# A change to a kernel

A Trainium2 kernel in raw Bass. Each change is traced through the code before it is run; then its result is given, and at the end why.

## The inputs

From the reference program:

~~~python
D_MODEL = 1024
BATCH = 1
SEQ = 1024
DEPTH = 1
HEAD_DIM = 64
A_HEADS = 8
A_KV = 2
A_REP = A_HEADS // A_KV
A_WINDOW = 128
A_BLOCK = 128
B_HEADS = 8
B_KV = 2
B_REP = B_HEADS // B_KV
CMP_LEN = 32
CMP_STRIDE = 16
CMP_HIDDEN = 256
SEL_BLOCK = 64
SEL_TOPN = 16
SEL_Q_CHUNK = 64
B_WINDOW = 512
B_WIN_BLOCK = 128
N_BUCKETS = 32
MAX_EXACT = 16
MAX_DIST = 128
TOTAL_HEADS = A_HEADS + B_HEADS
N_GROUPS = 4
EXPERTS_PER_GROUP = 8
N_EXPERTS = N_GROUPS * EXPERTS_PER_GROUP
TOP_K_IN_GROUP = 2
EXPERT_FF = 512
MOE_BLOCK = 128
RMS_EPS = 1e-5
NEG = -1e30
FORCE = 1e9
A_QW = A_HEADS * HEAD_DIM
A_KVW = A_KV * HEAD_DIM
B_QW = B_HEADS * HEAD_DIM
B_KVW = B_KV * HEAD_DIM
IN_SIZES = (A_QW, A_KVW, A_KVW, B_QW, B_KVW, B_KVW, B_KVW, B_KVW, B_KVW, B_KVW, 3 * B_HEADS, 2 * D_MODEL)
IN_COLS = sum(IN_SIZES)
kernel_name = "hybrid_swa_sink_nsa_hier_moe"
_drawn_inputs = setup_inputs
def setup_inputs(seed: int = 0) -> dict:
    key = jax.random.key(seed)
    keys = iter(jax.random.split(key, 24))
    nrm = lambda shape, scale: jax.random.normal(next(keys), shape, jnp.float32) * scale
    L = DEPTH
    return {
        "x": nrm((BATCH, SEQ, D_MODEL), 1.0),
        "rel_bias": nrm((N_BUCKETS, TOTAL_HEADS), 0.5),
        "norm_mix": 1.0 + nrm((L, D_MODEL), 0.1),
        "w_in": nrm((L, D_MODEL, IN_COLS), D_MODEL ** -0.5),
        "a_sinks": nrm((L, A_HEADS), 0.5),
        "cmp_pos_k": nrm((L, CMP_LEN, HEAD_DIM), 0.5),
        "cmp_w1_k": nrm((L, CMP_LEN * HEAD_DIM, CMP_HIDDEN), (CMP_LEN * HEAD_DIM) ** -0.5),
        "cmp_w2_k": nrm((L, CMP_HIDDEN, HEAD_DIM), CMP_HIDDEN ** -0.5),
        "cmp_pos_v": nrm((L, CMP_LEN, HEAD_DIM), 0.5),
        "cmp_w1_v": nrm((L, CMP_LEN * HEAD_DIM, CMP_HIDDEN), (CMP_LEN * HEAD_DIM) ** -0.5),
        "cmp_w2_v": nrm((L, CMP_HIDDEN, HEAD_DIM), CMP_HIDDEN ** -0.5),
        "w_br_a": nrm((L, A_QW, D_MODEL), A_QW ** -0.5),
        "w_br_b": nrm((L, B_QW, D_MODEL), B_QW ** -0.5),
        "w_out": nrm((L, D_MODEL, D_MODEL), D_MODEL ** -0.5),
        "norm_ffn": 1.0 + nrm((L, D_MODEL), 0.1),
        "w_group": nrm((L, D_MODEL, N_GROUPS), D_MODEL ** -0.5),
        "b_group": nrm((L, N_GROUPS), 0.01),
        "w_expert": nrm((L, D_MODEL, N_EXPERTS), D_MODEL ** -0.5),
        "b_expert": nrm((L, N_EXPERTS), 0.01),
        "w1": nrm((L, N_EXPERTS, D_MODEL, EXPERT_FF), D_MODEL ** -0.5),
        "w3": nrm((L, N_EXPERTS, D_MODEL, EXPERT_FF), D_MODEL ** -0.5),
        "w2": nrm((L, N_EXPERTS, EXPERT_FF, D_MODEL), EXPERT_FF ** -0.5),
        "norm_final": 1.0 + nrm((D_MODEL,), 0.1),
    }
def setup_inputs(seed=0):
    import zlib
    import numpy as np
    out = dict(_drawn_inputs(seed))
    spreads = {}
    factors = {'a_sinks': 6.97, 'b_group': 3.968, 'b_expert': 4.384}
    for name, (base, spread) in spreads.items():
        noise = np.random.default_rng([zlib.crc32(name.encode()), seed]).standard_normal(out[name].shape)
        drawn = base * np.exp(spread * noise) if base else spread * noise
        out[name] = __import__('jax').numpy.asarray(drawn.astype(out[name].dtype))
    for name, factor in factors.items():
        out[name] = (out[name] * factor).astype(out[name].dtype)
    return out
~~~

## The kernel

This version passes the check below. Parts that the changes do not touch are left out, as marked.

~~~python
from contextlib import ExitStack
import numpy as np
import concourse.bass as bass
from concourse import mybir
F32 = mybir.dt.float32
BF16 = mybir.dt.bfloat16
I32 = mybir.dt.int32
ALU = mybir.AluOpType
ACT = mybir.ActivationFunctionType
X = mybir.AxisListType.X
P = 128
SEQ = 1024
D = 1024
DH = 64
REP = 4
WIN_BLOCKS = 4
NB = 63
NE = 32
NG = 4
EPG = NE // NG
FF = 512
TT = SEQ // P
KT = D // P
SLOTS = 64
MAXB = NE + 2 * SEQ // SLOTS
EPS = 1e-5
NEG = -1e30
SC = DH ** -0.5
GELU_C = 0.7978845608028654
AQ, AK, AV, BQ, BKC, BVC, BKS, BVS, BKW, BVW, BG, MG = 0, 512, 640, 768, 1280, 1408, 1536, 1664, 1792, 1920, 2048, 2072
VG_W = 3 * P + 24
RV = 384
# ... lines 33 to 46 left out
def attention_units():
    units = []
    for i in range(TT):
        units += [(i, "A", r, list(range(max(0, i - 1), i + 1))) for r in range(REP)]
        units += [(i, "C", 0, [0])]
        both = [REP * g + r for r in range(REP) for g in range(2)]
        units += [(i, "W", h, list(range(max(0, i - WIN_BLOCKS), i + 1))) for h in both]
        units += [(i, "S", h, list(range(i + 1))) for h in both]
    return units
def build(nc, t, out):
    ctx = ExitStack()
    def sb(name, shape, dt=F32):
        return ctx.enter_context(nc.sbuf_tensor(name, shape, dt))
    def sem(name):
        return ctx.enter_context(nc.semaphore(name))
    def scratch(name, shape):
        return nc.dram_tensor(name, shape, F32, kind="Internal").ap()
    rvec_d = scratch("rvec_d", (16, P, RV))
    h2_d = scratch("h2_d", (SEQ, D))
    rows_d = scratch("rows_d", ((MAXB + 1) * SLOTS, D))
    gates_d = scratch("gates_d", (KT, P, 2, SEQ))
    WA = sb("WA", [P, 24576])
    BA = sb("BA", [P, 25600])
    def wa(a, b, pat=None, /, **kw):
        v = WA[:, a:b]
        return v.rearrange(pat, **kw) if pat else v
    def ba(a, b, pat=None, /, **kw):
        v = BA[:, a:b]
        return v.rearrange(pat, **kw) if pat else v
# ... lines 76 to 97 left out
    PB = ba(22528, 25600, "p (b n) -> p b n", b=3)
# ... lines 99 to 105 left out
    junk = ba(23552, 24576)
    ident = sb("ident", [P, P])
    tri = sb("tri", [P, P], BF16)
    ones = sb("ones", [P, P], BF16)
# ... lines 110 to 112 left out
    pos = sb("pos", [P, 2, 16])
    w2c = sb("w2c", [P, 2, 2, DH])
    kcz = sb("kcz", [P, P])
    vcz = sb("vcz", [P, P])
# ... lines 117 to 133 left out
    PS = ctx.enter_context(nc.psum_tensor("PS", [P, 8, 512], F32))
    names = """small_in gT_in x_in0 x_in1 x_in2 x_in3 x_in4 x_in5 x_in6 x_in7 const_ready std_done xs_ready xT_ps hnT_done
# ... lines 136 to 139 left out
        hn2_done h2T_ps h2T_done log_ps log_done zero_done routed scattered wr_in
        we0 we1 we2 we3 we4 we5 we6 we7 we8 x_blk x_tr xT_evac mm1 mm3 tanh_done hid_done hT_ps hT_done y_ps y_evac y_st
        g_in0 g_in1 fin_in0 fin_in1 fin_in2 fin_in3 fin_in4 fin_in5 fin_in6 fin_in7 g_in2 g_in3 g_in4 g_in5 g_in6 g_in7 comb_std comb_done out_st0 out_st1 act_step h2_st0 h2_st1 gate_in gw_in0 gw_in1 gst0 gst1 hu_done loop_left gelu_arg tanh_gates nsink_done comb_sum gfin_in assigned route_arg route_exp route_ps masks_ready tables y_free""".split()
    S = {n: sem(n) for n in names}
# ... lines 144 to 151 left out
    NBLK = len(blocks)
    jobs = [(name, c, hf) for c, (name, _, _) in enumerate(blocks) for hf in range(2)]
    jobs = [jobs[0], jobs[2], jobs[1], jobs[3]] + [("vg", 0, i) for i in range(TT)] + jobs[4:]
    job_of = {c: j for j, (name, c, h) in enumerate(jobs) if name != "vg" and h == 1}
    units = attention_units()
    NU = len(units)
# ... lines 158 to 172 left out
    def unit_cost(u):
        return 0.9 + 0.0025 * P * len(u[3]) * (2 if u[1] == "A" else 1)
    NGT = 4 * KT
    ZPARTS = 8
# ... lines 177 to 179 left out
    for n, u in enumerate(units):
        spent += unit_cost(u)
        want = NGT * KT if n >= NU - 5 else min(NGT * KT, int(NGT * KT * spent / whole))
        here = []
        while step_no < want and (not here or step_no % KT or n == NU - 5):
            here.append(step_no)
            step_no += 1
# ... lines 187 to 190 left out
    def groups_before(n, parity):
        return (n + 1 - parity) // 2
# ... lines 193 to 196 left out
    th = ba(9728, 9984)
    hu = ba(9984, 10240)
    hv = ba(10240, 10496)
    hT = ba(10496, 10752, "p (j n) -> p j n", j=2)
    ysb = ba(10752, 11264)
    fin_h = ba(12288, 20480, "p (t n) -> p t n", t=TT)
# ... lines 203 to 208 left out
    W3 = [at(o + 4096, o + 8192, "p (k n) -> p k n", k=KT) for at, o in slot_at]
    W2 = [at(o + 8192, o + 12288, "p (k n) -> p k n", k=4) for at, o in slot_at]
    NW = len(slot_at)
    hot = WA[0:32, 8192:8960].rearrange("p (w n) -> p w n", w=2)
# ... lines 213 to 232 left out
    junk2 = ba(24576, 25600)
    def load_expert(sp, e, par, used=None):
        for j, (name, dst, k) in enumerate((("w1", W1, KT), ("w3", W3, KT), ("w2", W2, 4))):
            if used is not None:
                sp.wait_ge(S[("mm1", "mm3", "y_ps")[j]], used)
            order = "e (k p) n -> e p k n" if name == "w2" else "e (p k) n -> e p k n"
            src = t[name].rearrange(order, p=P)[bass.ds(e, 1)].rearrange("e p k n -> (e p) k n")
            sp.dma_start(dst[par][:, :, :], src).then_inc(S[f"we{3 * par + j}"], 16)
    def store_out(sp, i):
        sp.wait_ge(S["comb_done"], i + 1)
        sp.dma_start(out.rearrange("b t n -> (b t) n")[P * i:P * i + P, :], fin_o[:, i % 2, :]).then_inc(S[f"out_st{i % 2}"], 16)
    SMALL = [(tab[:, :], t["rel_bias"]),
# ... lines 245 to 250 left out
    NSMALL = len(SMALL)
    lgs = sb("lgs", [P, TT, NG + NE])
    def evacuate(eng, name, c, h, bank, copy):
        ps = PS[:, bank, :]
        tk = 512 * h
        if name in ("kc", "vc"):
            w = "kv".index(name[0])
            cut = 1 if h == 0 else 0
            for g in range(2):
                src = ps[DH * g:DH * g + DH, :]
                yield copy(c2[0:DH, w, g, tk:tk + 512], src)
                yield copy(c2[DH:P, w, g, tk - 1 + cut:tk + 511], src[:, cut:512])
        elif name in ("ka", "ks", "kw"):
            yield copy(kz[:, "asw".index(name[1]), tk:tk + 512], ps)
# ... lines 265 to 271 left out
    def group_copies(n):
        u, members = groups[n]
        i, br, h, kbs = units[u]
        ps = PS[:, 4 + n % 2, :].rearrange("p (m t) -> p m t", t=P)
        if br == "C":
            return [(pcT[:, :, :], ps)]
        if br == "A":
            return [(pT[:, SLOT0["A"] + kb, :, h, :], ps[:, 2 * kb:2 * kb + 2, :]) for kb in range(len(kbs))]
        g, r, kb0 = h // REP, h % REP, members[0][1]
        s = SLOT0[br] + kb0
        return [(pT[:, s:s + len(members), g, r, :], ps[:, 0:len(members), :])]
    def slot_free(eng, n):
        i, br = units[groups[n][0]][:2]
        if i >= 1:
            eng.wait_ge(S["pv_done"], pv_order.index((i - 1, br)) + 1)
    @block.sync
    def _(sp):
        x_k = t["x"].rearrange("b (t p) n -> (b t) p n", p=P)
        def block_weights(c):
            for j in range(2):
                sp.dma_start(ws[:, c % 6, :, 64 * j:64 * j + 64],
                             w_in_k[:, :, blocks[c][1 + j]:blocks[c][1 + j] + 64]).then_inc(S[f"w_in{c % 6}"], 16)
# ... lines 294 to 322 left out
        def gate_weights(wi):
            dt, j = wi // 2, wi % 2
            sp.dma_start(gw[:, j, :, :], w_in_k[:, :, MG + D * j + P * dt:MG + D * j + P * dt + P]) \
                .then_inc(S[f"gw_in{j}"], 16)
# ... lines 327 to 331 left out
        for n in range(NGT):
            dt, j, hf = n // 4, n // 2 % 2, n % 2
            sp.wait_ge(S["gate_act"], n + 1)
            sp.dma_start(gates_d[dt, :, j, 512 * hf:512 * hf + 512], gst[:, n % 2, :]).then_inc(S[f"gst{n % 2}"], 16)
            if hf == 1 and n // 2 + 2 < 2 * KT:
                gate_weights(n // 2 + 2)
            if n < ZPARTS:
# ... lines 339 to 344 left out
        for dt in range(KT):
# ... lines 346 to 349 left out
            for j in range(2):
                for g in range(2):
                    sp.dma_start(wbr[DH * g:DH * g + DH, b, 4 * j:4 * j + 4, :],
                                 wbr_d[j][g, :, :, P * dt:P * dt + P]).then_inc(S[f"m_in{b}"], 16)
            sp.dma_start(gin[:, b, :, :], gates_d[dt]).then_inc(S[f"m_in{b}"], 16)
# ... lines 355 to 377 left out
        sp.wait_ge(S["routed"], 1)
        def reload(e, par):
            used = sp.value_load(starts_i[0:1, bass.ds(e - NW + 1, 1)], min_val=1, max_val=MAXB)
            load_expert(sp, e, par, used)
        with sp.Fori(1, NE // NW) as e3:
            for par in range(NW):
                reload(e3 * NW + par, par)
        for e in range(NE - NE % NW, NE):
            reload(e, e % NW)
# ... lines 387 to 395 left out
    def _(pe):
        def evacuated(j):
            if j >= 4:
                pe.wait_ge(S["proj_act" if j % 2 == 0 else "proj_dve"], (j - 4) // 2 + 1)
        pe.wait_ge(S["const_ready"], 1)
        def turn_tokens(i):
            pe.wait_ge(S["xs_ready"], i + 1)
            if i >= 2:
                pe.wait_ge(S["hnT_done"], i - 1)
            for k in range(KT):
                mm = pe.transpose(PS[:, 4 + 2 * (i % 2) + k // 4, P * (k % 4):P * (k % 4) + P],
                                  xs[:, i % 2, P * k:P * k + P], ident[:, :])
            mm.then_inc(S["xT_ps"], 1)
        for i in range(4):
            turn_tokens(i)
        def hidden(w):
            pe.wait_ge(S["xblk_done"], w + 1)
            pe.wait_ge(S[f"w1_in{w}"], 16)
            for ht in range(2):
                for l in range(16):
                    mm = pe.matmul(PS[:, 6 + w, 126 * ht:126 * ht + 126], w1c[:, l, P * ht:P * ht + P],
                                   xblk[:, l, :, :], start=(l == 0), stop=(l == 15))
            mm.then_inc(S["hid_ps"], 1)
        for j, (name, c, h) in enumerate(jobs):
# ... lines 420 to 444 left out
            if j == 19:
                pe.wait_ge(S["gelu_dve"], 1)
                for ht in range(2):
                    mm = pe.matmul(PS[0:DH, 4, 0:126], w2c[:, 0, ht, :], gel[:, 2, 126 * ht:126 * ht + 126],
                                   start=(ht == 0), stop=(ht == 1))
                mm.then_inc(S["cmp_ps"], 1)
            if j == 21:
                hidden(1)
            if j == 27:
                pe.wait_ge(S["gelu_dve"], 2)
                for g in range(2):
                    for ht in range(2):
                        mm = pe.matmul(PS[0:NB, 5, DH * g:DH * g + DH],
                                       gel[:, 2, 126 * ht + NB * g:126 * ht + NB * g + NB],
                                       w2c[:, 1, ht, :], start=(ht == 0), stop=(ht == 1))
                mm.then_inc(S["cmp_ps"], 1)
        def scores(u):
# ... lines 462 to 467 left out
            if u == 0:
                pe.wait_ge(S["proj_act"], len(jobs) // 2)
                pe.wait_ge(S["proj_dve"], len(jobs) // 2)
                pe.wait_ge(S["cmp_done"], 2)
            q = slice(P * i, P * i + P)
            if br == "A":
                for g in range(2):
                    rows = slice(DH * g, DH * g + DH)
                    mm = pe.matmul(PS[:, b0 + g, 0:n], qa[rows, h, q], kz[rows, 0, k0:k0 + n], start=True, stop=True)
                mm.then_inc(S["s_ready"], 1)
# ... lines 478 to 481 left out
            else:
                w = 1 if br == "S" else 2
                for a in range(0, n, 512):
                    e = min(n, a + 512)
                    for g in range(2):
                        rows, bank = slice(DH * g, DH * g + DH), 2 * ((u + g) % 2) + a // 512
                        mm = pe.matmul(PS[:, bank, 0:e - a], qb[rows, h, q], kz[rows, w, k0 + a:k0 + e],
                                       start=True, stop=True)
                        if e == n:
                            mm.then_inc(S["s_ready"], 1)
        def turn(u):
            i, br, h, kbs = units[u]
            pe.wait_ge(S["scaled"], u + 1)
            for n in range(first_group[u], first_group[u + 1]):
                if n >= 2:
                    pe.wait_ge(S["evac_act" if n % 2 == 0 else "evac_dve"], n // 2)
                for m, (g, kb) in enumerate(groups[n][1]):
# ... lines 499 to 502 left out
                    else:
                        src = PB[:, u % 3, P * kb:P * kb + P]
                    mm = pe.transpose(PS[:, 4 + n % 2, P * m:P * m + P], src, ident[:, :])
                mm.then_inc(S["t_done"], 1)
        def values(i, br):
# ... lines 508 to 511 left out
            kbs = units[m][3]
            if br == "A" and i >= 1:
                pe.wait_ge(S["o_evac"], 2 * i)
            if br == "C":
# ... lines 516 to 518 left out
            else:
                bank, w = 7, "ASW".index(br)
                for n, kb in enumerate(kbs):
                    for g in range(2):
                        mm = pe.matmul(PS[DH * g:DH * g + DH, bank, :], v_sb[:, w, kb, DH * g:DH * g + DH],
                                       pT[:, SLOT0[br] + n, g, :, :], start=(br == "A" and n == 0),
                                       stop=(br != "A" or n == len(kbs) - 1), skip_group_check=True)
            mm.then_inc(S["pv_done"], 1)
        def gate_step(step):
            n, k = step // KT, step % KT
            dt, j, hf = n // 4, n // 2 % 2, n % 2
            if k == 0:
                if n >= 1:
                    pe.wait_ge(S["gate_act"], n)
                if hf == 0:
                    pe.wait_ge(S[f"gw_in{j}"], 16 * (dt + 1))
            mm = pe.matmul(PS[:, 6, :], gw[:, j, k, :], hnT[:, k, 512 * hf:512 * hf + 512],
                           start=(k == 0), stop=(k == KT - 1))
            if k == KT - 1:
                mm.then_inc(S["gate_in"], 1)
        for n in range(NU + 3):
            if n < NU:
                if units[n][1] in "AC" or units[n][2] < REP:
                    scores(n)
                for step in steps_at[n]:
                    gate_step(step)
            if 2 <= n < NU + 2:
                turn(n - 2)
            if n >= 3 and (n - 3) == last_of[units[n - 3][:2]]:
                values(*units[n - 3][:2])
        for dt in range(KT):
            for hf in range(2):
                pi = 2 * dt + hf
                b0 = 2 * (pi % 4)
                if pi == 0:
                    pe.wait_ge(S["o_evac"], 2 * TT)
                    pe.wait_ge(S["gate_act"], NGT)
                if pi >= 4:
                    pe.wait_ge(S["merge_dve"], pi - 3)
                if hf == 0:
                    pe.wait_ge(S[f"m_in{dt % 2}"], 80 * (dt // 2 + 1))
                sl = slice(512 * hf, 512 * hf + 512)
                for j, o in enumerate((qa, qb)):
                    for r in range(REP):
                        mm = pe.matmul(PS[:, b0 + j, :], wbr[:, dt % 2, 4 * j + r, :], o[:, r, sl],
                                       start=(r == 0), stop=(r == REP - 1))
                mm.then_inc(S["merge_ps"], 1)
        def turn_normed(i):
            pe.wait_ge(S["hn2_done"], i + 1)
            if i >= 1:
                pe.wait_ge(S["h2T_done"], i)
            for k in range(KT):
                mm = pe.transpose(PS[:, 4 + k // 4, P * (k % 4):P * (k % 4) + P], mT[:, i, k, :], ident[:, :])
            mm.then_inc(S["h2T_ps"], 1)
        def router(i):
            pe.wait_ge(S["h2T_done"], i + 1)
            if i == 0:
                pe.wait_ge(S["wr_in"], 64)
            if i >= 1:
                pe.wait_ge(S["log_done"], i)
            for k in range(KT):
                mm = pe.matmul(PS[:, 6, 0:96], h2T[:, i % 2, k, :], wr[:, k, :], start=(k == 0), stop=(k == KT - 1))
            mm.then_inc(S["log_ps"], 1)
        pe.wait_ge(S["wout_in"], 16)
        pe.wait_ge(S["merge_dve"], 2 * KT)
        for i in range(TT + 1):
            if i < TT:
                if i >= 2:
                    pe.wait_ge(S["h2_done"], i - 1)
                for n in range(2):
                    for k in range(KT):
                        mm = pe.matmul(PS[:, 2 * (i % 2) + n, :], mT[:, i, k, :], wout[:, k, 512 * n:512 * n + 512],
                                       start=(k == 0), stop=(k == KT - 1))
                    if n == 0 and i >= 1:
                        turn_normed(i - 1)
                mm.then_inc(S["out_ps"], 1)
            else:
                turn_normed(i - 1)
            if i >= 1:
                router(i - 1)
        pe.wait_ge(S["assigned"], 1)
        pe.matmul(PS[:, 0, 0:256], tri[:, :], assign[:, :], start=True, stop=True)
        pe.matmul(PS[:, 1, 0:256], ones[:, :], assign[:, :], start=True, stop=True).then_inc(S["route_ps"], 1)
        def turn_rows():
            for c in range(4):
                mm = pe.transpose(PS[:, 7, P * c:P * c + P], xin[:, P * c:P * c + P], ident[:, :])
            mm.then_inc(S["x_tr"], 1)
        pe.wait_ge(S["routed"], 1)
        pe.wait_ge(S["x_blk"], 32)
        turn_rows()
        def expert(e, nth, par):
            lo = pe.value_load(starts_i[0:1, bass.ds(e, 1)], min_val=0, max_val=MAXB)
            hi = pe.value_load(starts_i[0:1, bass.ds(e + 1, 1)], min_val=1, max_val=MAXB)
            landed = pe.snap(nth * 16)
            with pe.Fori(lo, hi) as b:
                rows_in = pe.snap(b * 32 + 64)
                pe.wait_ge(S["xT_evac"], b + 1)
                for bank, w in ((0, W1), (1, W3)):
                    pe.wait_ge(S[f"we{3 * par + bank}"], landed)
                    for k in range(KT):
                        for h in range(2):
                            mm = pe.matmul(PS[DH * h:DH * h + DH, bank, 0:256], xT[:, k, :],
                                           w[par][:, k, 256 * h:256 * h + 256], start=(k == 0), stop=(k == KT - 1))
                    mm.then_inc(S["mm1" if bank == 0 else "mm3"], 1)
                pe.wait_ge(S["hid_done"], b + 1)
                for j in range(2):
                    mm = pe.transpose(PS[:, 2, P * j:P * j + P], hv[:, P * j:P * j + P], ident[:, :])
                mm.then_inc(S["hT_ps"], 1)
                pe.wait_ge(S["x_blk"], rows_in)
                turn_rows()
                pe.wait_ge(S["hT_done"], b + 1)
                pe.wait_ge(S[f"we{3 * par + 2}"], landed)
                for f in range(4):
                    for n in range(2):
                        mm = pe.matmul(PS[DH * n:DH * n + DH, 3, :], hT[:, f % 2, SLOTS * (f // 2):SLOTS * (f // 2) + SLOTS],
                                       W2[par][:, f, 512 * n:512 * n + 512], start=(f == 0), stop=(f == 3))
                mm.then_inc(S["y_ps"], 1)
        with pe.Fori(0, NE // NW) as e3:
            for par in range(NW):
                expert(e3 * NW + par, e3 + 1, par)
        for e in range(NE - NE % NW, NE):
            expert(e, e // NW + 1, e % NW)
    @block.scalar
    def _(act):
        act.dma_start(gT[:, :], t["norm_mix"].rearrange("(k p) -> p k", p=P), allow_slow_non_contiguous=True) \
            .then_inc(S["gT_in"], 16)
        act.wait_ge(S["const_ready"], 1)
        for i in range(TT):
            act.wait_ge(S[f"x_in{i}"], 16)
            nc.scalar.activation(xsq, xt[i], ACT.Square, accum_out=stat[:, 0, i:i + 1]).then_inc(S["act_step"], 1)
            act.wait_ge(S["act_step"], i + 1)
            nc.scalar.activation(stat[:, 1, i:i + 1], stat[:, 0, i:i + 1], ACT.Sqrt, bias=eps_t[:, :],
                                 scale=1.0 / D).then_inc(S["std_done"], 1)
        for j, (name, c, h) in enumerate(jobs):
            if j % 2 == 0:
                act.wait_ge(S["proj_ps"], j + 1)
                for ins in evacuate(act, name, c, h, j % 4, nc.scalar.copy):
                    last = ins
                last.then_inc(S["proj_act"], 1)
            if j in (15, 23):
                w = 0 if j == 15 else 1
                act.wait_ge(S["gelu_arg"], w + 1)
                nc.scalar.activation(gel[:, 1, :], gel[:, 0, :], ACT.Tanh, scale=GELU_C).then_inc(S["gelu_act"], 1)
            if j == 23:
                act.wait_ge(S["proj_act"], 12)
                act.wait_ge(S["proj_dve"], 6)
                nc.scalar.activation(gates[:, :, :], gates[:, :, :], ACT.Tanh, scale=0.5).then_inc(S["tanh_gates"], 1)
        def move_group(n):
            act.wait_ge(S["t_done"], n + 1)
            slot_free(act, n)
            for dst, src in group_copies(n):
                last = nc.scalar.copy(dst, src)
            last.then_inc(S["evac_act"], 1)
        for n in range(NU + 3):
            if n < NU:
                i, br, h, kbs = units[n]
                act.wait_ge(S["front"], n + 1)
                if n >= 3:
                    act.wait_ge(S["t_done"], first_group[n - 2])
                nk = P * len(kbs)
                s0, v = 2 * (n % 2), n % 4
                if br == "A":
                    nc.scalar.activation(esk[:, v, :], esk[:, v, :], ACT.Exp)
                    for g in range(2):
                        last = nc.scalar.activation(PB[:, n % 3, nk * g:nk * g + nk], PS[:, s0 + g, 0:nk],
                                                    ACT.Exp, bias=ngm[:, v, g:g + 1], scale=SC,
                                                    accum_out=den[:, v, g:g + 1])
                elif br == "C":
                    last = nc.scalar.activation(pc[:, :, :], pc[:, :, :], ACT.Exp, scale=SC)
                else:
                    a = min(nk, 512)
                    src = PS[:, s0:s0 + 2, :].rearrange("p a n -> p (a n)")[:, 0:nk]
                    last = nc.scalar.activation(PB[:, n % 3, 0:nk], src, ACT.Exp, bias=ngm[:, v, 0:1], scale=SC,
                                                accum_out=den[:, v, 0:1])
                last.then_inc(S["exp_done"], 1)
                for m in tile_done_at.get(n, ()):
                    act.wait_ge(S["gate_in"], m + 1)
                    if m >= 2:
                        act.wait_ge(S[f"gst{m % 2}"], 16 * (m // 2))
                    nc.scalar.activation(gst[:, m % 2, :], PS[:, 6, :], ACT.Tanh, scale=0.5).then_inc(S["gate_act"], 1)
            if 2 <= n < NU + 2:
                for m in range(first_group[n - 2], first_group[n - 1]):
                    if m % 2 == 0:
                        move_group(m)
            if n >= 3 and (n - 3) == last_of[units[n - 3][:2]]:
                i, br = units[n - 3][:2]
                if br in "AS":
                    act.wait_ge(S["pv_done"], pv_order.index((i, br)) + 1)
                    act.wait_ge(S["s_ready"], last_of[(i, br)] + 1)
                    dst = (qa if br == "A" else qb)[:, :, P * i:P * i + P]
                    nc.scalar.copy(dst, PS[:, 7, :].rearrange("p (r t) -> p r t", r=REP)) \
                        .then_inc(S["o_evac"], 1)
        act.wait_ge(S["merge_ps"], 2 * KT)
        for i in range(TT + 1):
            if i >= 1:
                m = i - 1
                act.wait_ge(S["h2T_ps"], m + 1)
                if m >= 2:
                    act.wait_ge(S["log_ps"], m - 1)
                nc.scalar.copy(h2T[:, m % 2, :, :].rearrange("p (a k) n -> p a (k n)", a=2), PS[:, 4:6, :]) \
                    .then_inc(S["h2T_done"], 1)
            if i < TT:
                act.wait_ge(S["h2_done"], i + 1)
                nc.scalar.activation(junk2[:, :], h2[:, i % 2, :], ACT.Square,
                                     accum_out=stat[:, 0, i:i + 1]).then_inc(S["act_step"], 1)
                act.wait_ge(S["act_step"], TT + i + 1)
                nc.scalar.activation(stat[:, 1, i:i + 1], stat[:, 0, i:i + 1], ACT.Sqrt, bias=eps_t[:, :],
                                     scale=1.0 / D).then_inc(S["h2_std"], 1)
        act.wait_ge(S["route_arg"], 1)
        nc.scalar.activation(G4[4][:, :, :], G4[3][:, :, :], ACT.Exp)
        nc.scalar.activation(G8[5][:, :], G8[4][:, :], ACT.Exp).then_inc(S["route_exp"], 1)
# ... lines 730 to 733 left out
        def gate_and_rows(b):
            act.wait_ge(S["mm1"], b + 1)
            nc.scalar.activation(th[:, :], PS[:, 0, 0:256], ACT.Tanh, scale=0.5).then_inc(S["tanh_done"], 1)
            act.wait_ge(S["x_tr"], b + 2)
            act.wait_ge(S["mm3"], b + 1)
            nc.scalar.copy(xT_out, xT_ps).then_inc(S["xT_evac"], 1)
        def put_rows(b):
            act.wait_ge(S["y_ps"], b + 1)
            nc.scalar.copy(ysb[:, :], PS[:, 3, :]).then_inc(S["y_evac"], 1)
            act.wait_ge(S["y_evac"], b + 1)
            for n in range(2):
                act.dma_start(rows_d[bass.ds(b * SLOTS, SLOTS), 512 * n:512 * n + 512],
                              ysb[DH * n:DH * n + DH, :]).then_inc(S["y_st"], 16)
        gate_and_rows(0)
        put_rows(0)
        with act.Fori(1, total) as b:
            gate_and_rows(b)
            act.wait_ge(S["y_st"], act.snap(b * 32))
            put_rows(b)
        act.wait_ge(S["y_st"], act.snap(total * 32))
        act.sem_inc(S["loop_left"], 1)
        for i in range(TT):
# ... lines 756 to 762 left out
    def _(dve):
        steps = [0]
        def step(ins):
            steps[0] += 1
            ins.then_inc(S["dve_step"], 1)
            dve.wait_ge(S["dve_step"], steps[0])
# ... lines 769 to 783 left out
        def blocks_plus_pos(w):
            b = c2[:, w, 0, 0:1]
            src = bass.AP(b.tensor, b.offset, [list(b.ap[0]), [2, 16], [SEQ, 2], [16, NB]])
            dve.tensor_tensor(xblk[:, :, :, :], src, pos[:, w, :].unsqueeze(2).unsqueeze(3).to_broadcast([P, 16, 2, NB]),
                              ALU.add).then_inc(S["xblk_done"], 1)
        for j, (name, c, h) in enumerate(jobs):
# ... lines 790 to 818 left out
            if j == 21:
                dve.wait_ge(S["cmp_ps"], 1)
                dve.wait_ge(S["kz_zero"], 1)
                dve.tensor_scalar(kcz[0:DH, 0:NB], PS[0:DH, 4, 0:NB], 0.5, None, ALU.mult)
                dve.tensor_scalar(kcz[DH:P, DH:DH + NB], PS[0:DH, 4, NB:2 * NB], 0.5, None, ALU.mult) \
                    .then_inc(S["cmp_done"], 1)
            if j == 27:
                dve.wait_ge(S["tanh_gates"], 1)
                step(dve.tensor_scalar(gates[:, :, :], gates[:, :, :], 0.5, 0.5, ALU.mult, ALU.add))
            if j == 29:
                dve.wait_ge(S["cmp_ps"], 2)
                for g in range(2):
                    last = dve.tensor_scalar(vcz[DH * g:DH * g + NB, DH * g:DH * g + DH], PS[0:NB, 5, DH * g:DH * g + DH],
                                             0.5, None, ALU.mult)
                last.then_inc(S["cmp_done"], 1)
        dve.wait_ge(S["bias_in"], 16)
        def front(n):
# ... lines 836 to 853 left out
            else:
                s = PS[:, s0:s0 + 2, :].rearrange("p a n -> p (a n)")
                near = min(nk, 256)
                ins = dve.tensor_tensor(s[:, nk - near:nk], s[:, nk - near:nk], bias[:, 8 + h, 256 - near:256], ALU.add)
                if br == "W" and i >= WIN_BLOCKS:
                    ins = dve.tensor_tensor(s[:, 0:P], s[:, 0:P], winmask[:, :], ALU.add)
                step(ins)
# ... lines 861 to 889 left out
                        dve.wait_ge(S["t_done"], m + 1)
                        slot_free(dve, m)
                        for dst, src in group_copies(m):
                            last = dve.tensor_copy(dst, src)
                        last.then_inc(S["evac_dve"], 1)
        for pi in range(2 * KT):
            b0, m, b, sl = 2 * (pi % 4), pi % 2, pi // 2 % 2, slice(512 * (pi % 2), 512 * (pi % 2) + 512)
            dve.wait_ge(S[f"m_in{b}"], 80 * (pi // 4 + 1))
            dve.wait_ge(S["merge_ps"], pi + 1)
            for j in range(2):
                ins = dve.scalar_tensor_tensor(tmp[:, m, j, :], gin[:, b, j, sl], 1.0, PS[:, b0 + j, :],
                                               ALU.add, ALU.mult)
            step(ins)
            dt, hf = pi // 2, pi % 2
            dst = mT[:, 4 * hf:4 * hf + 4, dt, :]
            dve.tensor_tensor(dst, tmp[:, m, 0, :].rearrange("p (t n) -> p t n", n=P),
                              tmp[:, m, 1, :].rearrange("p (t n) -> p t n", n=P), ALU.add).then_inc(S["merge_dve"], 1)
        def logits(m):
            dve.wait_ge(S["log_ps"], m + 1)
            dve.tensor_tensor(lgs[:, m, :], PS[:, 6, 0:36], rbias[:, :], ALU.add).then_inc(S["log_done"], 1)
        dve.wait_ge(S["gff_in"], 16)
        dve.wait_ge(S["wr_in"], 64)
        for i in range(TT + 1):
            if i < TT:
                dve.wait_ge(S["out_ps"], i + 1)
                dve.wait_ge(S[f"xr_in{i % 2}"], 16 * (i // 2 + 1))
                if i >= 2:
                    dve.wait_ge(S[f"h2_st{i % 2}"], 16 * (i // 2))
                    dve.wait_ge(S["hn2_done"], i - 1)
                src = PS[:, 2 * (i % 2):2 * (i % 2) + 2, :].rearrange("p a n -> p (a n)")
                dve.scalar_tensor_tensor(h2[:, i % 2, :], src, 0.5, xr[:, i % 2, :], ALU.mult, ALU.add) \
                    .then_inc(S["h2_done"], 1)
                dve.wait_ge(S["h2_std"], i + 1)
                dve.wait_ge(S["h2_done"], i + 1)
                step(dve.reciprocal(stat[:, 2, i:i + 1], stat[:, 1, i:i + 1]))
                dve.scalar_tensor_tensor(mT[:, i, :, :], h2[:, i % 2, :].rearrange("p (n k) -> p k n", k=KT),
                                         stat[:, 2, i:i + 1], gff.rearrange("p (n k) -> p k n", k=KT),
                                         ALU.mult, ALU.mult).then_inc(S["hn2_done"], 1)
            if i >= 1:
                logits(i - 1)
        def first_of_max(src, scores_out, best, rev, a, b, c):
            n = rev.shape[-1]
            step(dve.tensor_reduce(best, src, X, ALU.max))
            step(dve.tensor_tensor(a, src, best.unsqueeze(2).to_broadcast([P, TT, n]), ALU.is_equal))
            step(dve.tensor_tensor(b, a, rev.unsqueeze(1).to_broadcast([P, TT, n]), ALU.mult))
            step(dve.tensor_reduce(c, b, X, ALU.max))
            step(dve.tensor_tensor(scores_out, b, c.unsqueeze(2).to_broadcast([P, TT, n]), ALU.is_equal))
        dve.wait_ge(S["tables"], 1)
        dve.wait_ge(S["log_done"], TT)
        L4, LE = lgs[:, :, 0:NG], lgs[:, :, NG:NG + NE]
        first_of_max(L4, G4[2][:, :, :], G8[0], rev4, G4[0][:, :, :], G4[1][:, :, :], G8[1])
        step(dve.tensor_tensor(G4[3][:, :, :], L4, G8[0].unsqueeze(2).to_broadcast([P, TT, NG]), ALU.subtract))
        step(dve.tensor_scalar(G4[0][:, :, :], G4[2][:, :, :], -NEG, NEG, ALU.mult, ALU.add))
        step(dve.tensor_tensor(G32[0].rearrange("p t (g e) -> p t g e", g=NG), LE.rearrange("p t (g e) -> p t g e", g=NG),
                               G4[0][:, :, :].unsqueeze(3).to_broadcast([P, TT, NG, EPG]), ALU.add))
        first_of_max(G32[0], onehot[0], G8[2], rev32, G32[1], G32[2], G8[1])
        step(dve.scalar_tensor_tensor(G32[3], onehot[0], 2 * NEG, G32[0], ALU.mult, ALU.add))
        first_of_max(G32[3], onehot[1], G8[3], rev32, G32[1], G32[2], G8[1])
        dve.tensor_tensor(assign[:, :].rearrange("p (t n) -> p t n", t=TT), onehot[0], onehot[1], ALU.add) \
            .then_inc(S["assigned"], 1)
        dve.tensor_tensor(G8[4], G8[3], G8[2], ALU.subtract).then_inc(S["route_arg"], 1)
        dve.wait_ge(S["route_exp"], 1)
        step(dve.tensor_reduce(G8[6], G4[4][:, :, :], X, ALU.add))
        step(dve.scalar_tensor_tensor(G8[7], G8[5], 1.0, G8[6], ALU.add, ALU.mult))
        step(dve.reciprocal(tokw[:, 0, :], G8[7]))
        step(dve.tensor_tensor(tokw[:, 1, :], tokw[:, 0, :], G8[5], ALU.mult))
        dve.wait_ge(S["route_ps"], 1)
        tot = PS[:, 1, 0:256].rearrange("p (t n) -> p t n", t=TT)
        step(dve.memset(offs[:, 0, :], 0.0))
        for i in range(1, TT):
            step(dve.tensor_tensor(offs[:, i, :], offs[:, i - 1, :], tot[:, i - 1, :], ALU.add))
        step(dve.tensor_tensor(cnt, offs[:, TT - 1, :], tot[:, TT - 1, :], ALU.add))
        b15 = big.rearrange("p e f -> p (e f)")[:, 0:NE * 15].rearrange("p (e f) -> p e f", e=NE)
        step(dve.tensor_tensor(b15, cnt.unsqueeze(2).to_broadcast([P, NE, 15]), lim.unsqueeze(1).to_broadcast([P, NE, 15]),
                               ALU.is_gt))
        step(dve.tensor_reduce(nblk, b15, X, ALU.add))
        step(dve.tensor_scalar(nblk, nblk, 1.0, None, ALU.add))
        step(dve.tensor_tensor(big, nblk.unsqueeze(1).to_broadcast([P, NE, NE]), upto, ALU.mult))
        step(dve.memset(starts_f[:, 0:1], 0.0))
        step(dve.tensor_reduce(starts_f[:, 1:NE + 1], big, X, ALU.add))
        step(dve.tensor_copy(starts_i[:, :], starts_f[:, :]))
        step(dve.tensor_scalar(base32, starts_f[:, 0:NE], float(SLOTS), None, ALU.mult))
        step(dve.tensor_tensor(offs[:, :, :], offs[:, :, :], base32.unsqueeze(1).to_broadcast([P, TT, NE]), ALU.add))
        step(dve.tensor_tensor(offs[:, :, :], offs[:, :, :], PS[:, 0, 0:256].rearrange("p (t n) -> p t n", t=TT), ALU.add))
        for c in range(2):
            step(dve.tensor_tensor(G32[1], onehot[c], offs[:, :, :], ALU.mult))
            step(dve.tensor_reduce(G8[8 + c], G32[1], X, ALU.add))
            step(dve.tensor_copy(slots_i[:, c, :], G8[8 + c]))
        dve.sem_inc(S["routed"], 1)
        total = dve.value_load(starts_i[0:1, NE:NE + 1], min_val=NE, max_val=MAXB)
        with dve.Fori(0, total) as b:
            dve.wait_ge(S["tanh_done"], b + 1)
            dve.scalar_tensor_tensor(hu[:, :], th[:, :], 1.0, PS[:, 0, 0:256], ALU.add, ALU.mult).then_inc(S["hu_done"], 1)
            dve.wait_ge(S["hu_done"], b + 1)
            dve.wait_ge(S["mm3"], b + 1)
            dve.scalar_tensor_tensor(hv[:, :], hu[:, :], 0.5, PS[:, 1, 0:256], ALU.mult, ALU.mult) \
                .then_inc(S["hid_done"], 1)
            dve.wait_ge(S["hT_ps"], b + 1)
            dve.tensor_copy(hT[:, :, :].rearrange("p j n -> p (j n)"), PS[:, 2, 0:256]).then_inc(S["hT_done"], 1)
        dve.wait_ge(S["gfin_in"], 16)
        def add_rows(i):
            dve.wait_ge(S[f"fin_in{i}"], 16)
            dve.wait_ge(S[f"g_in{i}"], 32)
            step(dve.scalar_tensor_tensor(fin_h[:, i, :], fin_y[:, i, 0, :], tokw[:, 0, i:i + 1], fin_h[:, i, :],
                                          ALU.mult, ALU.add))
            dve.scalar_tensor_tensor(fin_h[:, i, :], fin_y[:, i, 1, :], tokw[:, 1, i:i + 1], fin_h[:, i, :],
                                     ALU.mult, ALU.add).then_inc(S["comb_sum"], 1)
        for n in range(TT + 1):
            if n < TT:
                add_rows(n)
            if n == 0:
                continue
            i = n - 1
            m = i % 2
            dve.wait_ge(S["comb_std"], i + 1)
            step(dve.reciprocal(stat[:, 2, i:i + 1], stat[:, 1, i:i + 1]))
            if i >= 2:
                dve.wait_ge(S[f"out_st{m}"], 16 * (i // 2))
            dve.scalar_tensor_tensor(fin_o[:, m, :], fin_h[:, i, :], stat[:, 2, i:i + 1], gfin[:, :],
                                     ALU.mult, ALU.mult).then_inc(S["comb_done"], 1)
    @block.gpsimd
    def _(pool):
        steps = [0]
        def step(ins):
            steps[0] += 1
            ins.then_inc(S["pool_step"], 1)
            pool.wait_ge(S["pool_step"], steps[0])
        g = nc.gpsimd
        step(g.memset(ident[:, :], 0.0))
        step(g.memset(eps_t[:, :], EPS))
        step(g.memset(ones[:, :], 1.0))
        step(g.memset(tri[:, :], 1.0))
        step(g.memset(winmask[:, :], 0.0))
        step(g.memset(rowok[:, :], 1.0))
        step(g.memset(cmpmask[:, :, :], 0.0))
        step(g.affine_select(out=ident[:, :], in_=ident[:, :], compare_op=ALU.not_equal, fill=1.0, base=0,
                             pattern=[[-1, P]], channel_multiplier=1))
        pool.sem_inc(S["const_ready"], 1)
        for dst, src in SMALL:
            pool.dma_start(dst, src, allow_slow_non_contiguous=True).then_inc(S["small_in"], 16)
        step(g.memset(kcz[:, :], 0.0))
        step(g.memset(vcz[:, :], 0.0))
        g.memset(zeros, 0.0).then_inc(S["kz_zero"], 1)
        pool.wait_ge(S["kz_zero"], 1)
        step(g.affine_select(out=tri[:, :], in_=tri[:, :], compare_op=ALU.is_gt, fill=0.0, base=0,
                        pattern=[[1, P]], channel_multiplier=-1))
        step(g.affine_select(out=winmask[:, :], in_=winmask[:, :], compare_op=ALU.is_gt, fill=8 * NEG, base=0,
                        pattern=[[1, P]], channel_multiplier=-1))
        step(g.affine_select(out=rowok[:, :], in_=rowok[:, :], compare_op=ALU.is_ge, fill=0.0, base=-31,
                        pattern=[[0, 1]], channel_multiplier=1))
        g.affine_select(out=cmpmask[:, :, :], in_=cmpmask[:, :, :], compare_op=ALU.is_ge, fill=8 * NEG, base=-31,
                        pattern=[[P, TT], [-16, 64]], channel_multiplier=1).then_inc(S["masks_ready"], 1)
        for n, (i, br, h, kbs) in enumerate(units):
            nk, v = P * len(kbs), n % 4
            pool.wait_ge(S["back"], n + 1)
            if br == "A":
                for gg in range(2):
                    pr = PB[:, n % 3, nk * gg:nk * gg + nk]
                    last = g.tensor_scalar(pr, pr, rin[:, v, gg:gg + 1], None, ALU.mult)
            elif br == "C":
                last = g.tensor_tensor(pc[:, :, :], pc[:, :, :], rin[:, v, :].unsqueeze(2).to_broadcast([P, 8, 64]), ALU.mult)
            else:
                col = 3 * h + (1 if br == "S" else 2)
                pr = PB[:, n % 3, 0:nk]
                last = g.tensor_scalar(pr, pr, rin[:, v, 0:1], gates[:, i, col:col + 1], ALU.mult, ALU.mult)
            last.then_inc(S["scaled"], 1)
        pool.wait_ge(S["scaled"], NU)
        pool.wait_ge(S["t_done"], len(groups))
        pool.wait_ge(S["merge_ps"], 2 * KT)
        step(g.memset(wr[:, :, :], 0.0))
        pool.dma_start(wr[:, :, 0:NG], t["w_group"].rearrange("(p k) n -> p k n", p=P)).then_inc(S["wr_in"], 16)
        pool.dma_start(wr[:, :, NG:NG + NE], t["w_expert"].rearrange("(p k) n -> p k n", p=P)).then_inc(S["wr_in"], 16)
        pool.dma_start(rbias[:, 0:NG], t["b_group"].partition_broadcast(P)).then_inc(S["wr_in"], 16)
        pool.dma_start(rbias[:, NG:NG + NE], t["b_expert"].partition_broadcast(P)).then_inc(S["wr_in"], 16)
        pool.wait_ge(S["out_ps"], TT)
        step(g.iota(rev4, [[-1, NG]], base=NG, channel_multiplier=0, allow_small_or_imprecise_dtypes=True))
        step(g.iota(rev32, [[-1, NE]], base=NE, channel_multiplier=0, allow_small_or_imprecise_dtypes=True))
        step(g.iota(lim, [[SLOTS, 15]], base=SLOTS, channel_multiplier=0, allow_small_or_imprecise_dtypes=True))
        step(g.memset(upto, 1.0))
        g.affine_select(out=upto, in_=upto, compare_op=ALU.is_ge, fill=0.0, base=0,
                        pattern=[[1, NE], [-1, NE]], channel_multiplier=0).then_inc(S["tables"], 1)
        pool.wait_ge(S["routed"], 1)
        pool.wait_ge(S["zero_done"], 16 * ZPARTS)
        pool.wait_ge(S["hn2_done"], TT)
        for i in range(TT):
            for c in range(2):
                g.indirect_dma_start(rows_d[0:MAXB * SLOTS, :], bass.IndirectOffsetOnAxis(ap=slots_i[:, c, i:i + 1], axis=0),
                                     mT[:, i, :, :].rearrange("p k n -> p (k n)"), None).then_inc(S["scattered"], 16)
        pool.wait_ge(S["scattered"], 16 * 2 * TT)
        total = pool.value_load(starts_i[0:1, NE:NE + 1], min_val=NE, max_val=MAXB)
        for n in range(2):
            pool.dma_start(xin[SLOTS * n:SLOTS * n + SLOTS, :], rows_d[0:SLOTS, 512 * n:512 * n + 512]).then_inc(S["x_blk"], 16)
        with pool.Fori(0, total) as b:
            pool.wait_ge(S["x_tr"], b + 1)
            for n in range(2):
                pool.dma_start(xin[SLOTS * n:SLOTS * n + SLOTS, :],
                               rows_d[bass.ds(b * SLOTS + SLOTS, SLOTS), 512 * n:512 * n + 512]).then_inc(S["x_blk"], 16)
        pool.wait_ge(S["loop_left"], 1)
        for i in range(TT):
            for c in range(2):
                g.indirect_dma_start(fin_y[:, i, c, :], None, rows_d[0:MAXB * SLOTS, :],
                                     bass.IndirectOffsetOnAxis(ap=slots_i[:, c, i:i + 1], axis=0)).then_inc(S[f"g_in{i}"], 16)
    ctx.close()
INPUTS = ["x", "rel_bias", "norm_mix", "w_in", "a_sinks", "cmp_pos_k", "cmp_w1_k", "cmp_w2_k", "cmp_pos_v", "cmp_w1_v",
          "cmp_w2_v", "w_br_a", "w_br_b", "w_out", "norm_ffn", "w_group", "b_group", "w_expert", "b_expert", "w1", "w3",
          "w2", "norm_final"]
STACKED = [n for n in INPUTS if n not in ("x", "rel_bias", "norm_final")]
def kernel(**inputs):
# ... lines 1098 to 1102 left out
    arrays.update(bucket_hot=hot, distance_mask=mask)
    t = {}
    for n, a in arrays.items():
        ap = nc.dram_tensor(n, a.shape, mybir.dt.from_np(a.dtype), kind="ExternalInput").ap()
        t[n] = ap[0] if n in STACKED else ap
    out = nc.dram_tensor("out", (1, SEQ, D), F32, kind="ExternalOutput").ap()
# ... lines 1109 to 1112 left out
~~~

## The check

Each version is built for the chip and then run in the instruction-level simulator with its race detector on. The run must end, and the outputs must be finite and agree with the reference within bounds. A version can fail by a data race, a semaphore race, a deadlock, NaN or inf, wrong values, a read of memory that it has not written, or a refusal by the build. The simulator fills memory that was never written with NaN and refuses most reads of bytes that still belong to an earlier tile.

## Change 1, to the kernel above

~~~diff
--- before.py
+++ after.py
@@ -620,18 +620,20 @@
                             mm = pe.matmul(PS[DH * h:DH * h + DH, bank, 0:256], xT[:, k, :],
                                            w[par][:, k, 256 * h:256 * h + 256], start=(k == 0), stop=(k == KT - 1))
                     mm.then_inc(S["mm1" if bank == 0 else "mm3"], 1)
-                pe.wait_ge(S["hid_done"], b + 1)
-                for j in range(2):
-                    mm = pe.transpose(PS[:, 2, P * j:P * j + P], hv[:, P * j:P * j + P], ident[:, :])
-                mm.then_inc(S["hT_ps"], 1)
+                halves = [pe.snap(b * 2 + 1), pe.snap(b * 2 + 2)]
                 pe.wait_ge(S["x_blk"], rows_in)
                 turn_rows()
-                pe.wait_ge(S["hT_done"], b + 1)
+                for j in range(2):
+                    pe.wait_ge(S["hid_done"], halves[j])
+                    pe.transpose(PS[:, 2 + 2 * j, 0:P], hv[:, P * j:P * j + P], ident[:, :]).then_inc(S["hT_ps"], 1)
                 pe.wait_ge(S[f"we{3 * par + 2}"], landed)
-                for f in range(4):
-                    for n in range(2):
-                        mm = pe.matmul(PS[DH * n:DH * n + DH, 3, :], hT[:, f % 2, SLOTS * (f // 2):SLOTS * (f // 2) + SLOTS],
-                                       W2[par][:, f, 512 * n:512 * n + 512], start=(f == 0), stop=(f == 3))
+                for j in range(2):
+                    pe.wait_ge(S["hT_done"], halves[j])
+                    for h in range(2):
+                        for n in range(2):
+                            mm = pe.matmul(PS[DH * n:DH * n + DH, 3, :], hT[:, j, SLOTS * h:SLOTS * h + SLOTS],
+                                           W2[par][:, 2 * h + j, 512 * n:512 * n + 512],
+                                           start=(j == 0 and h == 0), stop=(j == 1 and h == 1))
                 mm.then_inc(S["y_ps"], 1)
         with pe.Fori(0, NE // NW) as e3:
             for par in range(NW):
@@ -982,10 +984,14 @@
             dve.scalar_tensor_tensor(hu[:, :], th[:, :], 1.0, PS[:, 0, 0:256], ALU.add, ALU.mult).then_inc(S["hu_done"], 1)
             dve.wait_ge(S["hu_done"], b + 1)
             dve.wait_ge(S["mm3"], b + 1)
-            dve.scalar_tensor_tensor(hv[:, :], hu[:, :], 0.5, PS[:, 1, 0:256], ALU.mult, ALU.mult) \
-                .then_inc(S["hid_done"], 1)
-            dve.wait_ge(S["hT_ps"], b + 1)
-            dve.tensor_copy(hT[:, :, :].rearrange("p j n -> p (j n)"), PS[:, 2, 0:256]).then_inc(S["hT_done"], 1)
+            halves = [dve.snap(b * 2 + 1), dve.snap(b * 2 + 2)]
+            for j in range(2):
+                part = slice(P * j, P * j + P)
+                dve.scalar_tensor_tensor(hv[:, part], hu[:, part], 0.5, PS[:, 1, part], ALU.mult, ALU.mult) \
+                    .then_inc(S["hid_done"], 1)
+            for j in range(2):
+                dve.wait_ge(S["hT_ps"], halves[j])
+                dve.tensor_copy(hT[:, j, :], PS[:, 2 + 2 * j, 0:P]).then_inc(S["hT_done"], 1)
         dve.wait_ge(S["gfin_in"], 16)
         def add_rows(i):
             dve.wait_ge(S[f"fin_in{i}"], 16)
~~~

### Trace

1. The diff, hunk by hunk.
 - PE `expert`: the single `hid_done` wait, the two transposes into bank 2 and the one `hT_ps` increment are removed. `halves` = 2b+1, 2b+2 is added.
 - PE: `x_blk` wait plus `turn_rows()` (xin, bank 7, `x_tr`) now come before the hv transposes.
 - PE: each half waits `hid_done`, transposes to `PS[:, 2 + 2 * j, 0:P]` (banks 2 and 4) and increments `hT_ps`.
 - PE: the y matmuls (bank 3) loop over j, h, n, with an `hT_done` wait per j. `y_ps` still increments once.
 - DVE: hv is written in two halves with two `hid_done` increments. hT is copied in two halves from banks 2 and 4, each after an `hT_ps` wait and followed by an `hT_done` increment.

2. Semaphore counts. DVE makes two `hid_done` and two `hT_done` increments per trip, and PE two `hT_ps`.
 - b=0: thresholds are 1 and 2 on all three. b=20: 41 and 42. b=63, the last that the bound MAXB = 32 + 2048/64 = 64 allows: 127 and 128.
 - Each count enters trip b at exactly 2b, so 2b+1 is met only by this trip's first half. Each semaphore has one incrementing engine.
 - In the printed code their only waiters are the rewritten ones. `mm1`, `mm3` and `y_ps` stay at one per block, so `reload`'s `used` and ACT's b+1 still match.

3. Does moving `turn_rows` earlier break bank 7 or xin? The trip starts with `pe.wait_ge(S["xT_evac"], b + 1)`.
 - ACT's copies of bank 7 increment that semaphore. `gate_and_rows(b)` waits `x_tr` b+2 and then copies, so b+1 covers the tile turned in the previous trip. The first copy precedes the loop in lines left out, but PE's top-of-loop wait is unchanged.
 - For xin, `rows_in` = 32b+64: the two initial loads give 32 and pool trip b gives 32 more, so b=0 needs 64. Pool trip b overwrites xin only after `x_tr` b+1, the previous turn.
 - On the last trip pool loads block `total`, and `rows_d` has MAXB+1 blocks. The move closes.

4. Could the new order form a waiting cycle? On b=0, PE issues mm1 and mm3, waits x_blk 64 (pool needs only x_tr 1, given by the turn before the loop), turns rows (x_tr 2), then waits `hid_done` 1.
 - ACT after mm1 does tanh, and its later wait x_tr 2 is already produced. DVE needs `tanh_done` 1, `hu_done` 1 and `mm3` 1, and writes both hv halves without waiting on PE's transposes.
 - PE transposes half 0 and half 1; DVE copies each; PE runs y. PE never needs DVE's first copy before issuing its second transpose, and DVE never needs y.
 - No arrow points back; a middle trip repeats this with 41 and 42. At the last trip the extra turned tile is consumed by ACT's copy as before.

5. Is hv overwritten under a transpose? DVE trip b+1 starts after `hT_ps` reached 2b+2, that is after the second transpose of trip b completed. Both halves of hv are then free. Within a trip, half 1 of hv is written while PE reads half 0: columns 128..255 against 0..127, disjoint.
 - hu: `hu_done` orders its write before both reads. The next hu write follows `hT_ps` 2b+2, which follows `hid_done` 2b+2, incremented by the second read's instruction. th at b+1 is rewritten by ACT after `mm1` b+2, which PE issues after `hT_done` 2b+2, hence after hu. Closed.

6. Is hT overwritten while y still reads it? DVE's copy of half 0 in trip b+1 waits `hT_ps` 2b+3. That increment rides on a transpose issued after trip b's y matmuls, and the Trainium skill's TensorE page states that MATMULs start and complete in program order. The y reads are therefore finished. Half 1 follows from 2b+4.

7. PSUM banks, pair by pair. The Trainium skill's PSUM page says two engines on one bank and quadrant at once raise a collision.
 - Bank 2: PE writes half 0, DVE reads after `hT_ps` 2b+1; the next PE write comes after PE waited `hT_done` 2b+1.
 - Bank 4: the same with 2b+2. While DVE reads bank 2, PE may write bank 4, and while DVE reads bank 4, PE may write bank 3: different banks. This is where two transposes sharing bank 2 would have collided, and they do not share it.
 - Bank 1: DVE's second hv read may overlap PE's write to bank 2. The next mm3 follows `hT_done` 2b+2, which follows both reads. Bank 0 is likewise covered.
 - Bank 4's earlier owner: `turn_normed` fills banks 4 and 5 and ACT copies them with `h2T_done`. `router(7)` on PE waits `h2T_done` 8, so the bank is idle before the experts start.

8. Bank 3 across trips: can y of b+1 overwrite it while ACT copies it? ACT runs `put_rows(b)`, waits `y_evac` b+1, then performs `gate_and_rows(b+1)`, whose tanh permits hu, hv, `hid_done` 2b+3 and `hT_done` 2b+3. PE waits for that before y of b+1. The order survives the removed single wait.

9. Values. hv rows are 64h+slot and columns are 0..255, so the transpose of columns 128j.. gives hT[:, j, 64h+slot] for ff = 256h + 128j + p.
 - W2 uses "(k p)", so k = 2h+j, exactly `2 * h + j`. The slice `SLOTS * h` agrees. The set of f is 0, 2, 1, 3 instead of 0, 1, 2, 3: only the summation order changes.

10. Accumulation flags. For n=0 (partitions 0..63) and n=1 (64..127) the first matmul is j=0, h=0 with start, and the last is j=1, h=1 with stop. The two groups lie in different quadrants, so neither start clears the other's bits. Bank 3 is written by nothing else between j=0 and j=1; waits there do not alter bits.

11. Operand legality. `scalar_tensor_tensor` has one PSUM input (bank 1) and one SBUF input, 128 fp32 columns each. The transposes write 128 fp32 columns into one bank. `tensor_copy` shapes are [128,128] on both sides, and hT[:, j, :] lies in the existing 9728..11264 region. No space is added. `snap` of b*2+1 has the form of the existing `b * 32 + 64`; two more registers per loop on PE and DVE is a small addition, though the register total cannot be formed here.

12. Weighing. No fault remains from the counts, the orders or the indexing. The riskiest new access is PE's transpose into bank 4 beside DVE's read of bank 2, where the banks differ, and its rewrite a trip later, which `pe.wait_ge(S["hT_done"], halves[j])` closes. The forecast is a pass, with register pressure the small remaining doubt.

Verdict before the run: it passes the check (chance of passing: 93 in 100).

### Result

The version passed the check. It also gave the right result on a Trainium2 chip.

## Why change 1 passed

A near version failed with a data race:

~~~text
PsumBankConflict: PSUM bank conflict (core 0): DVE READ(PS) and the earlier PE WRITE(PS) both use PSUM bank 2, partitions 0-31, and nothing orders them: the earlier instruction is PE instruction #2230 and engine DVE is only synchronized with PE instructions through #2229.
Prior Instruction I-3520 :  PE Matmult wait:S[hid_done]>=R[PE_tmp_3517] out=[dt.float32@PS_set+1152:[[4096, 128], [1, 128]]] in=[dt.float32@ident_set:[[128, 128], [1, 128]], dt.float32@BA_set+10368:[[25600, 128], [1, 128]]] start_tensor_calc=True stop_tensor_calc=True is_transpose=True tile_size=(128, 128) tile_position=(0, 0)  update:S[hT_ps]++1
[cut]
~~~

From that version to this one:

~~~diff
--- before.py
+++ after.py
@@ -626,5 +626,5 @@
                 for j in range(2):
                     pe.wait_ge(S["hid_done"], halves[j])
-                    pe.transpose(PS[:, 2, P * j:P * j + P], hv[:, P * j:P * j + P], ident[:, :]).then_inc(S["hT_ps"], 1)
+                    pe.transpose(PS[:, 2 + 2 * j, 0:P], hv[:, P * j:P * j + P], ident[:, :]).then_inc(S["hT_ps"], 1)
                 pe.wait_ge(S[f"we{3 * par + 2}"], landed)
                 for j in range(2):
@@ -992,5 +992,5 @@
             for j in range(2):
                 dve.wait_ge(S["hT_ps"], halves[j])
-                dve.tensor_copy(hT[:, j, :], PS[:, 2, P * j:P * j + P]).then_inc(S["hT_done"], 1)
+                dve.tensor_copy(hT[:, j, :], PS[:, 2 + 2 * j, 0:P]).then_inc(S["hT_done"], 1)
         dve.wait_ge(S["gfin_in"], 16)
         def add_rows(i):
~~~

The place that could most easily have broken is the overlap the change creates. DVE's copy of half 0 waits only for `halves[0]`, so PE may still be writing half 1's transpose. `PS[:, 2 + 2 * j, 0:P]` puts half 0 in bank 2 and half 1 in bank 4, so the overlapping accesses never share a bank. The Trainium skill's PSUM page gives the rule: two engines on one bank and quadrant at once collide, even at different columns.

The near version used `PS[:, 2, P * j:P * j + P]` for both halves. Its message names the second transpose: output offset 1152 is 2 × 512 + 128, and input offset 10368 is hv's 10240 + 128. DVE was synchronized only through #2229, likely the first transpose, which gives 2b+1, while #2230 wrote the same bank. The DVE read is likely the copy of half 0.

In the old kernel the one `hT_ps` increment rode on the second transpose, so DVE read bank 2 only after both. Across trips, PE rewrites bank 2 after `hT_done` reaches 2b+1 and bank 4 after 2b+2. Bank 4's earlier use by `turn_normed` is closed when PE's `router` waits `h2T_done` up to 8.

The trace in hindsight. The forecast was right. Step 7 decided it: it named the two banks and said that sharing bank 2 "would have collided", which the near run shows. The counts recompute: 127 and 128 at b=63, `rows_in` 64 at b=0, f in the order 0, 2, 1, 3.

Step 4 is false in "DVE never needs y" across trips: ACT's `put_rows(b)` waits `y_ps` b+1 before the tanh that DVE's trip b+1 waits for. That dependence runs from an earlier trip to a later one, so no cycle forms; step 8 uses it correctly.

Step 3 placed ACT's first copy in left-out lines. The result settles that doubt and step 11's register doubt for this build.

To carry over. When a PSUM transfer is split so that a reader of the first part may run beside the writer of the second, check that the parts lie in different banks: disjoint columns of one bank over the same partitions still conflict.
